# A change to a kernel

A Trainium2 kernel in raw Bass. Each change is traced through the code before it is run; then its result is given, and at the end why.

## The inputs

From the reference program:

~~~python
D_MODEL = 1024
BATCH = 1
SEQ = 256
DEPTH = 2
N_EVEN = (DEPTH + 1) // 2
N_ODD = DEPTH // 2
EPS = 1e-6
GM_GROUPS = 4
GM_CH = D_MODEL // 8
GM_WIDTH = GM_GROUPS * GM_CH
GM_CHUNK = 128
POOL_WINDOWS = (2, 4, 8, 16)
POOL_GROUPS = len(POOL_WINDOWS)
POOL_CH = D_MODEL // 8
POOL_WIDTH = POOL_GROUPS * POOL_CH
POOL_MAXW = max(POOL_WINDOWS)
EVEN_IN = 2 * GM_WIDTH + POOL_WIDTH
EVEN_MIX = GM_WIDTH + POOL_WIDTH
DA_HEADS = D_MODEL // 128
DA_QK_DIM = 64
DA_V_DIM = 2 * DA_QK_DIM
DA_Q_WIDTH = DA_HEADS * 2 * DA_QK_DIM
DA_V_WIDTH = DA_HEADS * DA_V_DIM
ODD_IN = 2 * DA_Q_WIDTH + DA_V_WIDTH
Q_BLOCK = 128
ROPE_THETA = 10000.0
PEER_HEADS = 8
PEER_NKEYS = 128
PEER_EXPERTS = PEER_NKEYS * PEER_NKEYS
PEER_QDIM = 256
PEER_HALF = PEER_QDIM // 2
PEER_TOPK = 16
PEER_TOKEN_BLOCK = 128
DEPTH_2 = 1
N_MEM = 256
D_MIX = D_MODEL
HEAD_DIM = 64
RET_WIDTH = D_MIX // 2
RWKV_WIDTH = D_MIX - RET_WIDTH
RET_HEADS = RET_WIDTH // HEAD_DIM
RWKV_HEADS = RWKV_WIDTH // HEAD_DIM
def setup_inputs(seed=0):
    out = dict(first_inputs(seed))
    for name, value in second_inputs(seed + 1).items():
        if name != "x":
            out[name + "_2"] = value
    return out
def setup_inputs(seed=0):
    import zlib
    import numpy as np
    out = dict(_drawn_inputs(seed))
    spreads = {}
    factors = {'norm_mix': 3.981,
     'norm_ffn': 3.41,
     'ev_g_v': 8.0,
     'ev_b_s': 7.454,
     'ev_pool_scale': 6.049,
     'od_lam_q1': 8.0,
     'od_g_sub': 7.06,
     'ret_gn_w_2': 2.876,
     'ret_gn_b_2': 7.042,
     'rwkv_w_up_2': 8.0,
     'rwkv_a0_2': 3.865,
     'rwkv_a_up_2': 3.745,
     'rwkv_k_k_2': 3.352,
     'rwkv_k_a_2': 2.755,
     'rwkv_gn_w_2': 3.26,
     'rwkv_gn_b_2': 7.379,
     'norm_xattn_2': 8.0,
     'norm_mem_2': 7.089,
     'norm_mlp_2': 5.928}
    for name, (base, spread) in spreads.items():
        noise = np.random.default_rng([zlib.crc32(name.encode()), seed]).standard_normal(out[name].shape)
        drawn = base * np.exp(spread * noise) if base else spread * noise
        out[name] = __import__('jax').numpy.asarray(drawn.astype(out[name].dtype))
    for name, factor in factors.items():
        out[name] = (out[name] * factor).astype(out[name].dtype)
    return out
~~~

## The kernel

This version passes the check below. Parts that the changes do not touch are left out, as marked.

~~~python
import math
import numpy as np
import concourse.bass as bass
from concourse import mybir
F32 = mybir.dt.float32
F32R = mybir.dt.float32r
I32 = mybir.dt.int32
U32 = mybir.dt.uint32
ALU = mybir.AluOpType
ACT = mybir.ActivationFunctionType
AX_X = mybir.AxisListType.X
P = 128
# ... lines 13 to 15 left out
TT = T // P
BANK = 512
RING = 4
HEADS, TOPK, KEYS = 8, 16, 128
# ... lines 20 to 23 left out
LOWEST = -3.0e38
# ... lines 25 to 29 left out
def shape_constants():
# ... lines 31 to 42 left out
    parts = [
        ("ident", eye), ("ones", np.ones((P, P))), ("half_ones", same_half), ("rot", rot),
        ("iota", np.tile(p, (P, 1))), ("iota16", np.tile(np.arange(16), (P, 1))),
# ... lines 46 to 50 left out
    at = 0
# ... lines 52 to 60 left out
    diag = np.where(t <= s, 0.0, LOWEST).astype(np.float32)
# ... lines 62 to 75 left out
    before = (s < t) & chunk_same
# ... lines 77 to 87 left out
        self.sem = nc.alloc_semaphore(name)
# ... lines 89 to 105 left out
class Picks:
    def __init__(self, sb):
        self.top = sb("pick_top", [P, TT, 2, TOPK])
        self.at = sb("pick_at", [P, TT, 2, TOPK], U32)
        self.at_f = sb("pick_at_f", [P, TT, 2, TOPK])
        self.sums = sb("pick_sums", [P, TT, TOPK, TOPK])
        self.best = sb("pick_best", [P, TT, TOPK])
        self.place = sb("pick_place", [P, TT, TOPK], U32)
        self.digit = sb("pick_digit", [P, 2, TT, TOPK], U32)
        self.digit_f = sb("pick_digit_f", [P, 2, TT, TOPK])
        self.chosen = sb("pick_chosen", [P, 2, TT, HEADS * TOPK])
        self.expo = sb("pick_expo", [P, TT, HEADS, TOPK])
        self.total = sb("pick_total", [P, TT * HEADS])
        self.by_pick = sb("by_pick", [P, 3, T])
SCORES_AT = 112 * T
class Core:
    def __init__(self, nc, dram):
# ... lines 123 to 151 left out
        self.pick = Picks(sb)
# ... lines 153 to 160 left out
    def c(self, name):
        a, b = CONST[name]
        return self.const[:, a:b]
# ... lines 164 to 167 left out
        for _ in range(count):
# ... lines 169 to 173 left out
    def load_tile(self, sp, seg, n, slot):
        sp.wait_ge(self.sig("tiles_used").sem, n + (seg.first + 1))
        sp.dma_start(self.raw[:, slot, :], seg.tiles[n]).then_inc(self.sig(f"slot{slot}_loaded").sem, 16)
    def first_tiles(self, sp, k):
        if k < len(self.segments):
            for slot in range(RING):
                self.load_tile(sp, self.segments[k], slot, slot)
    def stream(self, sp, seg, k):
        if seg.count > RING:
            with sp.Fori(1, seg.count // RING) as g:
                for slot in range(RING):
                    self.load_tile(sp, seg, g * RING + slot, slot)
# ... lines 186 to 190 left out
    def make_high(self, act, seg, n, slot):
        act.wait_ge(self.sig(f"slot{slot}_loaded").sem, n * (16 // RING) + 16 * (seg.first // RING + 1))
        self.nc.scalar.activation(self.high[:, slot, :], self.raw[:, slot, :], ACT.Identity) \
            .then_inc(self.sig("high_ready").sem, 1)
    def make_low(self, eng, seg, n, slot):
        eng.wait_ge(self.sig("high_ready").sem, n + (seg.first + slot + 1))
        eng.tensor_tensor(self.low[:, slot, :], self.raw[:, slot, :], self.high[:, slot, :].bitcast(F32), ALU.subtract) \
            .then_inc(self.sig(f"low{slot}_ready").sem, 1)
    def wait_turn(self, pe, seg, turn, slot):
        pe.wait_ge(self.sig(f"low{slot}_ready").sem, turn + (seg.first // RING + 1))
    def first_parts(self, eng, kind):
        seg = self.segments[self.next_segment]
        for slot in range(RING - 1):
            if kind == "high":
                self.make_high(eng, seg, 0, slot)
            elif slot % 2 == (kind == "odd lows"):
                self.make_low(eng, seg, 0, slot)
    def paced(self, eng, seg, per_turn, ahead, make, finish, every=1, prepared=False):
        turns = seg.count // per_turn
        if not prepared:
            for n in range(ahead):
                make(0, n)
        def turn(i, last):
            for t in range(per_turn):
                if (t + 1) % every == 0:
                    finish(i, t)
                if not (last and t + ahead >= per_turn):
                    make(i, t + ahead)
# ... lines 219 to 222 left out
    def norm(self, src, gain, shift, scaled, dst=None):
# ... lines 224 to 227 left out
        sums = self.bank[4][:, 0:T]
# ... lines 229 to 231 left out
        def low(eng, k):
            eng.wait_ge(rounded.sem, rounded.at(k + 1))
            high = self.h_high[:, k, :].bitcast(F32)
            if shift is None:
                eng.tensor_tensor(self.h_low[:, k, :], scaled[:, k, :], high, ALU.subtract)
            else:
                eng.scalar_tensor_tensor(out=self.h_low[:, k, :], in0=scaled[:, k, :], scalar=shift[:, k:k + 1], in1=high,
                                         op0=ALU.add, op1=ALU.subtract)
        with nc.Block() as block:
# ... lines 241 to 260 left out
            def _(pe):
                for k in (0, 1, 5, 6, 7, 2, 3, 4):
# ... lines 263 to 268 left out
                    mm = nc.tensor.matmul(sums, self.c("ones"), scaled[:, k, :], start=(k == 0), stop=(k == 4))
# ... lines 270 to 272 left out
            def _(act):
# ... lines 274 to 277 left out
                nc.scalar.activation(root, sums, ACT.Sqrt, bias=self.c("eps"), scale=1.0 / D).then_inc(rooted.sem, 1)
# ... lines 279 to 285 left out
                def _(pool):
                    self.first_parts(pool, "odd lows")
                    for k in pool_lows:
                        low(pool, k)
# ... lines 290 to 294 left out
    def split(self, src, high, low):
        nc, rounded = self.nc, self.sig("norm_rounded")
        pairs = src.shape[1] // 2
        with nc.Block() as block:
            @block.scalar
            def _(act):
                self.first_parts(act, "high")
                for n in range(pairs):
                    nc.scalar.activation(high[:, 2 * n:2 * n + 2, :], src[:, 2 * n:2 * n + 2, :], ACT.Identity).then_inc(rounded.sem, 1)
            @block.vector
            def _(dve):
                self.first_parts(dve, "even lows")
                for n in range(pairs):
                    dve.wait_ge(rounded.sem, rounded.at(n + 1))
                    nc.vector.tensor_tensor(low[:, 2 * n:2 * n + 2, :], src[:, 2 * n:2 * n + 2, :],
                                            high[:, 2 * n:2 * n + 2, :].bitcast(F32), ALU.subtract)
            @block.gpsimd
            def _(pool):
                self.first_parts(pool, "odd lows")
            @block.tensor
            def _(pe):
                self.keep_warm(3)
        rounded.close(pairs)
    def product(self, out, slot, rhs, k, start, stop):
        high, low = self.high[:, slot, k * P:(k + 1) * P], self.low[:, slot, k * P:(k + 1) * P]
# ... lines 320 to 324 left out
    def linear(self, engine, take, groups=1, rhs=None, loads=()):
# ... lines 326 to 328 left out
        seg, k = self.take_segment()
        blocks = seg.count // groups
        per_turn = RING * groups
        with nc.Block() as block:
            @block.sync
            def _(sp):
                for dst, name in loads:
                    sp.dma_start(dst, self.dram[name]).then_inc(loaded.sem, 16)
                self.stream(sp, seg, k)
                if loads:
                    sp.wait_ge(loaded.sem, loaded.at(16 * len(loads)))
            @block.tensor
            def _(pe):
                with pe.Fori(0, blocks // RING) as turn:
                    for b in range(RING):
                        pe.wait_ge(free.sem, turn * RING + free.at(b + 1 - RING))
                        for g in range(groups):
                            slot = (b * groups + g) % RING
                            pe.wait_ge(sig(f"low{slot}_ready").sem,
                                       turn * groups + ((b * groups + g) // RING + seg.first // RING + 1))
                            for c in range(KB):
                                x = (rhs_high[:, g * KB + c, :], rhs_low[:, g * KB + c, :])
                                mm = self.product(self.bank[b][:, 0:T], slot, x, c, g + c == 0, g == groups - 1 and c == KB - 1)
# ... lines 352 to 360 left out
            def make_low(eng, slots):
                def make(i, t):
                    if t % RING in slots:
                        self.make_low(eng, seg, i * per_turn + (t - t % RING), t % RING)
                return make
            nothing = lambda i, t: None
            @block.scalar
            def _(act):
                self.paced(act, seg, per_turn, RING - 1, make_high(act), take_out(act) if engine == "scalar" else nothing, groups,
                           prepared=True)
            @block.vector
            def _(dve):
                self.paced(dve, seg, per_turn, RING - 1, make_low(dve, (0, 2)), take_out(dve) if engine == "vector" else nothing, groups,
                           prepared=True)
            @block.gpsimd
            def _(pool):
                self.paced(pool, seg, per_turn, RING - 1, make_low(pool, (1, 3)), nothing, prepared=True)
# ... lines 378 to 414 left out
        link(nc.vector.scalar_tensor_tensor(out=core.gain[:, 2 * layer + which, :], in0=scale, scalar=1.0,
                                            in1=core.col(f"{name}{layer}"), op0=ALU.add, op1=ALU.mult))
def setup(core):
# ... lines 418 to 433 left out
    with nc.Block() as block:
        @block.sync
        def _(sp):
            with sp.Fori(0, chunks // 4) as turn:
                for b in range(4):
                    sp.wait_ge(used.sem, turn * 4 + used.at(b + 1))
                    sp.dma_start(buffers[b], tiles[turn * 4 + b]).then_inc(sig(f"chunk{b}_loaded").sem, 16)
            core.first_tiles(sp, 0)
# ... lines 442 to 473 left out
        def _(dve):
# ... lines 475 to 484 left out
            def angles(which, quarter):
# ... lines 486 to 490 left out
                link(nc.vector.tensor_scalar(turns, turns, ROUND, None, ALU.subtract))
# ... lines 492 to 500 left out
            def partial(n):
# ... lines 502 to 505 left out
                link(nc.vector.tensor_tensor(weighed, last, core.silu[:].unsqueeze(2).to_broadcast([P, KB, P]), ALU.mult))
                nc.vector.tensor_reduce(partials[:, n % 2, :], weighed.rearrange("p c n -> p n c"), AX_X, ALU.add) \
# ... lines 508 to 534 left out
    for n, block in enumerate(src):
# ... lines 536 to 538 left out
def token_major(core, jobs):
# ... lines 540 to 542 left out
    for src, dst in jobs:
        blocks = src.shape[1]
        for t in range(TT):
# ... lines 546 to 549 left out
        def _(pe):
            for n, (src, dst, t, b) in enumerate(groups):
                if n >= 4:
                    pe.wait_ge(kept.sem, kept.at(n - 3))
                transposes(core, pe, [src[:, b + i, t * P:(t + 1) * P] for i in range(4)], [core.bank[n % 4]], turned)
        @block.scalar
        def _(act):
            for n, (src, dst, t, b) in enumerate(groups):
                act.wait_ge(turned.sem, turned.at(n + 1))
                nc.scalar.activation(dst[:, t, b * P:(b + 4) * P], core.bank[n % 4][:], ACT.Identity).then_inc(kept.sem, 1)
    turned.close(len(groups))
    kept.close(len(groups))
def even_mixer(core):
# ... lines 563 to 578 left out
    with nc.Block() as block:
        @block.sync
        def _(sp):
            n[0] = core.load(sp, [(spatial, "ev_w_s"), (bias, "ev_b_s"), (inv_count, "inv_count"),
                                    (w_pool, "ev_w_pool"), (mask, "even_mask")])
# ... lines 584 to 596 left out
        def _(act):
            nc.scalar.activation(v, v, ACT.Gelu).then_inc(gelus.sem, 1)
            nc.scalar.activation(u, u, ACT.Gelu)
            act.wait_ge(vars_.sem, vars_.at(1))
            nc.scalar.activation(root, var, ACT.Sqrt, bias=core.c("eps"), scale=1.0 / 512).then_inc(rooted.sem, 1)
        @block.vector
        def _(dve):
            link = Chain(step, dve)
            dve.wait_ge(means.sem, means.at(1))
            link(nc.vector.scalar_tensor_tensor(out=centred, in0=mean.unsqueeze(1).to_broadcast(wide), scalar=-1.0 / 512,
# ... lines 607 to 619 left out
            link(nc.vector.tensor_tensor(pooled, pooled, p, ALU.subtract))
            link(nc.vector.tensor_tensor(spatial, spatial, mask.unsqueeze(1).to_broadcast([P, 4, P]), ALU.mult))
            dve.wait_ge(rooted.sem, rooted.at(1))
            link(nc.vector.reciprocal(root, root))
            link(nc.vector.tensor_tensor(centred, centred, root.unsqueeze(1).to_broadcast(wide), ALU.mult))
# ... lines 625 to 631 left out
    with nc.Block() as block:
        @block.tensor
        def _(pe):
            for t in range(TT):
                for g in range(4):
                    mm = nc.tensor.matmul(core.bank[t][:, g * P:(g + 1) * P], tokens[:, t, g * P:(g + 1) * P],
                                          spatial[:, g, :], start=True, stop=True)
                mm.then_inc(mixed.sem, 1)
            for g in range(4):
                mm = nc.tensor.matmul(core.bank[4 + g][:, 0:T], w_pool[:, g, :], pooled[:, g, :], start=True, stop=True)
                mm.then_inc(pools.sem, 1)
        @block.vector
        def _(dve):
            link = Chain(step, dve)
            for t in range(TT):
# ... lines 647 to 652 left out
            step.used = link.n
        @block.scalar
        def _(act):
            for g in range(4):
                act.wait_ge(pools.sem, pools.at(g + 1))
                nc.scalar.activation(cat[:, 4 + g, :], core.bank[4 + g][:, 0:T], ACT.Identity, scale=core.col("ev_pool_scale", g))
    step.close(step.used)
    mixed.close(TT)
    pools.close(4)
    core.split(cat, core.h_high, core.h_low)
    core.linear("vector", core.add_to_x(lambda n: core.mod[:, 0, bass.ds(n + 2 * KB, 1)]))
def mixer_norm(core, layer):
    core.norm(core.x, core.gain[:, 2 * layer, :], core.mod[:, layer, 0:KB], view(core.arena, 0, 8, T))
def ffn_norm(core, layer):
    core.norm(core.x, core.gain[:, 2 * layer + 1, :], core.mod[:, layer, 3 * KB:4 * KB], view(core.arena, 0, 8, T))
def peer_queries(core, layer):
    nc, sig, A = core.nc, core.sig, core.arena
    queries, keys = view(A, 0, 16, T), view(A, 4096, 16, KEYS)
    core.linear("scalar", core.copy_to(queries), loads=[(A[:, 4096:4096 + 16 * KEYS], f"peer_keys{layer}")])
    scored, kept = sig("keys_scored"), sig("key_scores_kept")
    with nc.Block() as block:
        @block.tensor
        def _(pe):
            for g in range(TT * 4):
                t, first = g // 4, (g % 4) * 4
                if g >= 4:
                    pe.wait_ge(kept.sem, kept.at(g - 3))
                for q in range(4):
                    mm = nc.tensor.matmul(core.bank[g % 4][:, q * KEYS:(q + 1) * KEYS],
                                          queries[:, first + q, t * P:(t + 1) * P], keys[:, first + q, :],
                                          start=True, stop=True)
                mm.then_inc(scored.sem, 1)
        @block.scalar
        def _(act):
            for g in range(TT * 4):
                act.wait_ge(scored.sem, scored.at(g + 1))
                nc.scalar.activation(core.arena[:, SCORES_AT + g * BANK:SCORES_AT + (g + 1) * BANK], core.bank[g % 4][:], ACT.Identity) \
                    .then_inc(kept.sem, 1)
            core.first_parts(act, "high")
        @block.vector
        def _(dve):
            core.first_parts(dve, "even lows")
        @block.gpsimd
        def _(pool):
# ... lines 697 to 702 stand in the diff
    seg, k = core.take_segment()
# ... lines 704 to 710 stand in the diff
        def _(sp):
            core.stream(sp, seg, k)
        @block.tensor
        def _(pe):
            with pe.Fori(0, P // RING) as turn:
                for slot in range(RING):
                    pe.wait_ge(free.sem, turn * RING + free.at(slot + 1 - RING))
                    core.wait_turn(pe, seg, turn, slot)
                    for c in range(KB):
# ... lines 720 to 729 stand in the diff
                core.make_high(act, seg, i * RING + (t - t % RING), t % RING)
            def gelu(i, t):
                act.wait_ge(used.sem, i * RING + (seg.first + RING + t + 1))
                nc.scalar.activation(acts[:, i * RING + t, :], core.bank[t][:, 0:T], ACT.Gelu).then_inc(free.sem, 1)
            with act.Fori(0, safe) as i:
                for t in range(RING):
                    gelu(i, t)
                    high(i, t + RING - 1)
            act.wait_ge(picked.sem, picked.at(1))
            for i in range(safe, P // RING):
                for t in range(RING):
                    gelu(i, t)
                    if i * RING + t + RING - 1 < P:
                        high(i, t + RING - 1)
# ... lines 744 to 800 stand in the diff
    picked.close(1)
    free.close(P)
def peer_gates(core, layer):
    nc, sig, b = core.nc, core.sig, core.pick
    exped, gated, turned, step = sig("gates_exped"), sig("gates_ready"), sig("turned"), sig("dve_step")
    gates = b.expo[:].rearrange("p t h k -> p (t h) k")
    total = b.total[:]
    with nc.Block() as block:
        @block.scalar
        def _(act):
            nc.scalar.activation(b.expo[:], b.expo[:], ACT.Exp).then_inc(exped.sem, 1)
        @block.vector
        def _(dve):
            link = Chain(step, dve)
            dve.wait_ge(exped.sem, exped.at(1))
            link(nc.vector.tensor_reduce(total, gates, AX_X, ALU.add))
            link(nc.vector.reciprocal(total, total))
            nc.vector.tensor_tensor(gates, gates, total.unsqueeze(2).to_broadcast([P, TT * HEADS, TOPK]), ALU.mult) \
                .then_inc(gated.sem, 1)
            step.used = link.n
            for n in range(3):
                dve.wait_ge(turned.sem, turned.at(n + 1))
                nc.vector.tensor_copy(b.by_pick[:, n, :], core.bank[n][:, 0:T])
        @block.tensor
        def _(pe):
            for n in range(3):
                if n == 2:
                    core.keep_warm(3)
                    pe.wait_ge(gated.sem, gated.at(1))
                    src = [b.expo[:, t].rearrange("p h k -> p (h k)") for t in range(TT)]
                else:
                    src = [b.chosen[:, n, t, :] for t in range(TT)]
                transposes(core, pe, src, [core.bank[n]], turned)
    step.close(step.used)
    turned.close(3)
    exped.close(1)
    gated.close(1)
def peer_weigh(core, layer):
    nc, sig, b = core.nc, core.sig, core.pick
    seconds, firsts, spread, taken = (sig(n) for n in ("seconds_ready", "firsts_ready", "gates_spread", "gates_taken"))
    differ, distant, step = sig("differences_ready"), sig("distances_ready"), sig("dve_step")
    acts = view(core.arena, 0, P, T)
    first, second, gate = (b.by_pick[:, n, :] for n in range(3))
    turns, groups = T // 16, 4
    hot_first, hot_second = view(core.scratch, 0, 16, P), view(core.scratch, 2048, 16, P)
    group = lambda hot, g: hot[:, 4 * g:4 * g + 4, :]
    iota = core.c("iota")
# ... lines 848 to 857 left out
    with nc.Block() as block:
        if beside:
            @block.sync
            def _(sp):
                with sp.Fori(0, turns) as turn:
                    for n in range(3):
                        sp.wait_ge(used[n].sem, turn + used[n].at(1))
                        sp.dma_start(blocks[n], core.dram["ada_w1"][turn * 3 + n]).then_inc(sig(f"next_block{n}_loaded").sem, 16)
        @block.gpsimd
        def _(pool):
            with pool.Fori(0, turns) as turn:
                for g in range(groups):
                    pool.wait_ge(spread.sem, turn * groups + spread.at(g + 1))
                    mine = first[:, bass.ds(turn * 16 + 4 * g, 4)].unsqueeze(2).to_broadcast([P, 4, P])
                    nc.gpsimd.tensor_tensor(group(hot_first, g), iota.unsqueeze(1).to_broadcast([P, 4, P]), mine, ALU.subtract) \
                        .then_inc(differ.sem, 1)
# ... lines 874 to 895 left out
        def _(dve):
# ... lines 897 to 900 left out
            def onehots(turn, g):
                dve.wait_ge(spread.sem, turn * groups + spread.at(g + 1))
                for u in range(4):
                    token = turn * 16 + 4 * g + u
                    i = nc.vector.tensor_scalar(group(hot_second, g)[:, u, :], iota, second[:, bass.ds(token, 1)],
                                                gate[:, bass.ds(token, 1)], ALU.is_equal, ALU.mult)
# ... lines 907 to 948 left out
    for s in (seconds, firsts, spread, taken, differ, distant):
        s.close(turns * groups)
def peer_output(core, layer):
    nc, sig = core.nc, core.sig
    used, summed, rounded, split = sig("tiles_used"), sig("experts_summed"), sig("act_rounded"), sig("act_split")
    seg, k = core.take_segment()
    acts = view(core.arena, 0, P, T)
    out = [core.bank[4 + d // 2][:, (d % 2) * T:(d % 2 + 1) * T] for d in range(KB)]
    with nc.Block() as block:
        @block.sync
        def _(sp):
            core.stream(sp, seg, k)
        @block.tensor
        def _(pe):
            for d in range(4):
                nc.tensor.matmul(core.bank[4 + d][:], core.c("zeros"), core.const[:, 0:BANK], start=True, stop=False,
                                 skip_group_check=True)
            with pe.Fori(0, P // RING) as turn:
                for slot in range(RING):
                    core.wait_turn(pe, seg, turn, slot)
                    pe.wait_ge(split.sem, turn * RING + split.at(slot + 1))
                    x = (core.act_high[:, slot, :], core.act_low[:, slot, :])
                    for d in range(KB):
                        mm = core.product(out[d], slot, x, d, False, False)
                    mm.then_inc(used.sem, 1)
            for d in range(4):
                mm = nc.tensor.matmul(core.bank[4 + d][:], core.c("zeros"), core.const[:, 0:BANK], start=False, stop=True,
                                      skip_group_check=True)
            mm.then_inc(summed.sem, 1)
        def high(act):
            def make(i, t):
                core.make_high(act, seg, i * RING + (t - t % RING), t % RING)
                nc.scalar.activation(core.act_high[:, t % RING, :], acts[:, i * RING + t, :], ACT.Identity).then_inc(rounded.sem, 1)
            return make
        @block.scalar
        def _(act):
            def pace(i, t):
                act.wait_ge(used.sem, i * RING + (seg.first + RING + t + 1))
            core.paced(act, seg, RING, RING - 1, high(act), pace)
        @block.vector
        def _(dve):
            def make(i, t):
                dve.wait_ge(rounded.sem, i * RING + rounded.at(t + 1))
# ... lines 992 to 1009 stand in the diff
def peer(core, layer):
    ffn_norm(core, layer)
    peer_queries(core, layer)
    peer_scores(core, layer)
    peer_gates(core, layer)
    peer_weigh(core, layer)
    peer_output(core, layer)
def rope(core, src, dst, pairs, cos, sin):
    nc, sig = core.nc, core.sig
    swapped, taken, straight = sig("halves_swapped"), sig("halves_taken"), sig("straight_ready")
    step = sig("dve_step")
    two = [P, 2, T]
    cosb, sinb = (a.unsqueeze(1).to_broadcast(two) for a in (cos, sin))
    side = core.scratch[:, 0:4 * BANK].rearrange("p (b n t) -> p b n t", b=4, n=2)
    with nc.Block() as block:
        @block.tensor
        def _(pe):
            for n in range(pairs):
                if n >= 4:
                    pe.wait_ge(taken.sem, taken.at(n - 3))
                nc.tensor.matmul(core.bank[n % 4][:], core.c("rot"), src[:, 2 * n:2 * n + 2, :], start=True, stop=True) \
                    .then_inc(swapped.sem, 1)
            core.keep_warm(2)
        @block.gpsimd
        def _(pool):
            for n in range(pairs):
                nc.gpsimd.tensor_tensor(dst[:, 2 * n:2 * n + 2, :], src[:, 2 * n:2 * n + 2, :], cosb, ALU.mult) \
                    .then_inc(straight.sem, 1)
        @block.vector
        def _(dve):
            link = Chain(step, dve)
            for n in range(pairs):
                dve.wait_ge(swapped.sem, swapped.at(n + 1))
                i = nc.vector.tensor_tensor(side[:, n % 4], core.bank[n % 4][:].rearrange("p (n t) -> p n t", n=2), sinb, ALU.mult)
                i.then_inc(taken.sem, 1)
                dve.wait_ge(taken.sem, taken.at(n + 1))
                dve.wait_ge(straight.sem, straight.at(n + 1))
                part = dst[:, 2 * n:2 * n + 2, :]
                nc.vector.tensor_tensor(part, part, side[:, n % 4], ALU.add)
            step.used = link.n
    step.close(step.used)
    for s in (swapped, taken, straight):
        s.close(pairs)
def block_rms(core, src, blocks, ones, count, eps, squares, root, centre=None):
# ... lines 1054 to 1071 left out
        def _(act):
            for n in range(banks):
                act.wait_ge(summed.sem, summed.at(n + 1))
                nc.scalar.activation(root_f[:, n * BANK:(n + 1) * BANK], core.bank[4 + n][:], ACT.Ln, bias=eps,
                                     scale=1.0 / count).then_inc(logged.sem, 1)
            act.wait_ge(logged.sem, logged.at(banks))
            nc.scalar.activation(root_f, root_f, ACT.Exp, scale=-0.5)
# ... lines 1079 to 1096 left out
def odd_mixer(core):
# ... lines 1098 to 1104 left out
    peak, total, minus_lam = A[:, 22144:22152], A[:, 22152:22160], A[:, 22160:22164]
# ... lines 1106 to 1110 left out
    with nc.Block() as block:
        @block.tensor
        def _(pe):
            core.keep_warm(3)
        @block.vector
        def _(dve):
            link = Chain(step, dve)
            for i in range(2):
                link(nc.vector.tensor_tensor(product, lam[:, 2 * i], lam[:, 2 * i + 1], ALU.mult))
                link(nc.vector.tensor_reduce(minus_lam[:, i:i + 1], product, AX_X, ALU.add))
            nc.vector.tensor_scalar(gain, core.col("od_g_sub"), 1.0 - LAM_INIT, None, ALU.mult).then_inc(sig("lam_summed").sem, 1)
            dve.wait_ge(act_step.sem, act_step.at(1))
            link(nc.vector.tensor_tensor(minus_lam[:, 3:4], minus_lam[:, 1:2], minus_lam[:, 0:1], ALU.subtract))
            link(nc.vector.tensor_scalar(minus_lam[:, 3:4], minus_lam[:, 3:4], LAM_INIT, None, ALU.subtract))
            step.used = link.n
        @block.scalar
        def _(act):
            act.wait_ge(sig("lam_summed").sem, sig("lam_summed").at(1))
            nc.scalar.activation(minus_lam[:, 0:2], minus_lam[:, 0:2], ACT.Exp).then_inc(act_step.sem, 1)
# ... lines 1130 to 1136 left out
    sums = lambda h, m, i: of(total, h, m, i)
    minus_peak = lambda h, m, i: of(peak, h, m, i)
    span = (slice(0, P), slice(P, 3 * P))
    with nc.Block() as block:
        @block.tensor
        def _(pe):
            def scores(h):
# ... lines 1144 to 1151 left out
            scores(0)
            scores(1)
            for h in range(HEADS):
                if h + 2 < HEADS:
                    scores(h + 2)
# ... lines 1157 to 1173 left out
        def _(dve):
            link = Chain(step, dve)
            def peaks(h):
# ... lines 1177 to 1186 left out
                nc.vector.tensor_reduce(mine[:, 0:2], s[:, :, 0:P], AX_X, ALU.max)
                link(nc.vector.tensor_reduce(mine[:, 2:4], s[:, :, P:3 * P], AX_X, ALU.max))
                nc.vector.tensor_scalar(mine, mine, -1.0, None, ALU.mult).then_inc(peaked.sem, 1)
            peaks(0)
            for h in range(HEADS):
                if h + 1 < HEADS:
# ... lines 1193 to 1195 left out
                mine = total[:, 4 * (h % 2):4 * (h % 2) + 4]
                link(nc.vector.reciprocal(mine, mine))
                for i in range(2):
                    j = nc.vector.tensor_tensor(sums(h, 1, i), sums(h, 1, i), minus_lam[:, 3:4], ALU.mult)
                link(j)
                for i in range(2):
                    j = nc.vector.tensor_scalar(s[:, 1, span[i]], s[:, 1, span[i]], sums(h, 1, i), None, ALU.mult)
# ... lines 1203 to 1205 left out
                for i in range(2):
                    j = nc.vector.scalar_tensor_tensor(out=combined[:, h % 2, span[i]], in0=s[:, 0, span[i]], scalar=sums(h, 0, i),
# ... lines 1208 to 1211 left out
        def _(act):
            for h in range(HEADS + 1):
                if h < HEADS:
                    act.wait_ge(peaked.sem, peaked.at(h + 1))
                    s = probs[:, h % 2]
                    for m in range(2):
                        for i in range(2):
                            j = nc.scalar.activation(s[:, m, span[i]], s[:, m, span[i]], ACT.Exp, bias=minus_peak(h, m, i),
                                                     accum_out=sums(h, m, i))
# ... lines 1221 to 1224 left out
                if h < HEADS:
# ... lines 1226 to 1229 left out
    for s in (scored, peaked, exped, weighed, flipped, kept, mixed, scored_taken, mixed_taken):
        s.close(HEADS)
# ... lines 1232 to 1234 left out
        def _(dve):
            nc.vector.scalar_tensor_tensor(out=o, in0=o, scalar=gain, in1=root, op0=ALU.mult, op1=ALU.mult)
# ... lines 1237 to 1239 left out
    core.norm(core.x, core.col(gain), None, view(core.arena, 0, 8, T), dst=core.x)
# ... lines 1241 to 1246 left out
def retention(core):
    nc, sig, A = core.nc, core.sig, core.arena
    proj, turned, tokens = view(A, 0, 31, T), view(A, 10496, 8, T), view(A, 12544, 2, 4 * P)
    decay, scores = view(A, 13568, 8, 3 * P), view(A, 16640, 8, 3 * P)
# ... lines 1251 to 1262 left out
    with nc.Block() as block:
        @block.sync
        def _(sp):
            n[0] = core.load(sp, [(A[:, 13568:13568 + 8 * 384], "decay")] + later)
        @block.gpsimd
        def _(pool):
            pool.wait_ge(differ.sem, differ.at(4))
            for b in on_pool:
                i = nc.gpsimd.tensor_scalar(rows(shift, b), rows(shift, b), mu(b), None, ALU.mult)
            i.then_inc(scaled.sem, 1)
            pool.wait_ge(scaled.sem, scaled.at(1))
            for b in on_pool:
                nc.gpsimd.tensor_tensor(rows(p, b), rows(p, b), rows(shift, b), ALU.add)
        @block.tensor
        def _(pe):
# ... lines 1278 to 1284 left out
            for h in range(8):
# ... lines 1286 to 1288 left out
                nc.tensor.matmul(out[:, 0:T], tokens[:, 0, h * 64:(h + 1) * 64], scores[:, h, 0:T], start=True, stop=False,
                                 skip_group_check=True)
                nc.tensor.matmul(out[:, P:T], tokens[:, 1, h * 64:(h + 1) * 64], scores[:, h, T:3 * P], start=False, stop=True,
                                 skip_group_check=True).then_inc(mixed.sem, 1)
        @block.vector
        def _(dve):
            for blocks, channels in ((slice(0, 14), slice(0, P)), (slice(14, 15), slice(0, 32))):
                before, d = p[channels, blocks], shift[channels, blocks]
                nc.vector.tensor_tensor(d[:, :, 1:T], before[:, :, 0:T - 1], before[:, :, 1:T], ALU.subtract).then_inc(differ.sem, 1)
# ... lines 1298 to 1300 left out
            for h in range(8):
# ... lines 1302 to 1304 left out
                nc.vector.tensor_tensor(scores[:, h, :], core.bank[h % 4][:, 0:3 * P], decay[:, h, :], ALU.mult) \
                    .then_inc(decayed.sem, 1)
        @block.scalar
        def _(act):
            for b in range(4):
                act.wait_ge(mixed.sem, mixed.at(2 * b + 2))
                nc.scalar.activation(y[:, b, :], core.bank[4 + b][:, 0:T], ACT.Identity)
# ... lines 1312 to 1321 left out
        def _(pe):
            core.keep_warm(3)
        @block.scalar
        def _(act):
            nc.scalar.activation(squares, proj[:, 12:16], ACT.Silu).then_inc(gated.sem, 1)
        @block.vector
        def _(dve):
            link = Chain(step, dve)
            link(nc.vector.tensor_tensor(centred, centred, root, ALU.mult))
            link(scaled_and_shifted(core, centred, centred, "ret_gn_w_2", "ret_gn_b_2"))
            dve.wait_ge(gated.sem, gated.at(1))
            nc.vector.tensor_tensor(cat[:, 0:4], centred, squares, ALU.mult)
            step.used = link.n
    step.close(step.used)
    gated.close(1)
def rwkv(core):
# ... lines 1338 to 1347 left out
    hidden, sums = sig("hidden_ready"), sig("low_rank_ready")
    with nc.Block() as block:
        @block.scalar
        def _(act):
# ... lines 1352 to 1354 left out
            for b in range(4):
                act.wait_ge(sums.sem, sums.at(b + 1))
# ... lines 1357 to 1360 left out
        def _(pe):
            core.keep_warm(2)
            pe.wait_ge(hidden.sem, hidden.at(1))
            for b in range(4):
# ... lines 1365 to 1368 left out
                nc.tensor.matmul(core.bank[b][:, T:2 * T], g_up_tail[:, c], proj[0:32, 30], start=False, stop=True) \
                    .then_inc(sums.sem, 1)
        @block.vector
        def _(dve):
            for b in range(4):
                nc.vector.tensor_scalar(kk[:, b, :], k[:, b, :], core.col("rwkv_k_k_2", b), None, ALU.mult)
    hidden.close(1)
    sums.close(4)
# ... lines 1377 to 1382 left out
    with nc.Block() as block:
        @block.sync
        def _(sp):
            cols[0] = core.load(sp, [(reset, "reset")])
        @block.vector
        def _(dve):
# ... lines 1389 to 1399 left out
            for b in range(4):
                i = nc.vector.tensor_scalar(squares[:, b, :], a[:, b, :], 1.0, core.col("rwkv_k_a_2", b), ALU.subtract, ALU.mult)
# ... lines 1402 to 1406 left out
        def _(pe):
            pe.wait_ge(squared.sem, squared.at(1))
            for i in range(2):
                mm = nc.tensor.matmul(core.bank[i][:], core.c("half_ones"), flat(squares)[:, i * BANK:(i + 1) * BANK], start=True, stop=True)
            mm.then_inc(summed.sem, 1)
            core.keep_warm(7)
        @block.scalar
        def _(act):
            for i in range(2):
                part = flat(norm)[:, i * BANK:(i + 1) * BANK]
                act.wait_ge(bounded.sem, bounded.at(i + 1))
                nc.scalar.activation(part, part, ACT.Ln).then_inc(logged.sem, 1)
            act.wait_ge(logged.sem, logged.at(2))
            nc.scalar.activation(norm, norm, ACT.Exp, scale=-0.5).then_inc(rooted.sem, 1)
# ... lines 1421 to 1425 left out
    upto, before, inverse, rest = area(7), area(8), area(9), area(10)
# ... lines 1427 to 1430 left out
    with nc.Block() as block:
        @block.tensor
        def _(pe):
            core.keep_warm(12)
        @block.vector
        def _(dve):
            link = Chain(step, dve)
            link(nc.vector.tensor_tensor(before, decay_sum, decay_log, ALU.subtract))
            last = chunks(decay_sum)[:, :, CHUNK - 1:CHUNK].to_broadcast([P, 16, CHUNK])
            nc.vector.tensor_tensor(chunks(rest), last, chunks(decay_sum), ALU.subtract).then_inc(exped.sem, 1)
# ... lines 1441 to 1454 left out
        def _(act):
            act.wait_ge(exped.sem, exped.at(1))
            for dst, src, scale in ((upto, decay_sum, 1.0), (before, before, 1.0), (inverse, decay_sum, -1.0), (rest, rest, 1.0)):
                nc.scalar.activation(dst, src, ACT.Exp, scale=scale).then_inc(exped.sem, 1)
# ... lines 1459 to 1474 left out
    def tile(t):
# ... lines 1476 to 1478 left out
        mask = lambda i: masks[:, i, :].unsqueeze(1).to_broadcast([P, 4, P])
# ... lines 1480 to 1483 left out
            def _(pe):
                for n, (left, right, _, _) in enumerate(kinds):
                    for g in range(2):
                        for h in range(g, 8, 2):
                            mm = nc.tensor.matmul(core.bank[2 * n + g][:, (h // 2) * P:(h // 2 + 1) * P], left[half(h), h // 2, tk],
                                                  right[half(h), h // 2, tk], start=True, stop=True)
                        mm.then_inc(full.sem, 1)
            @block.vector
            def _(dve):
                for n, (_, _, dst, which) in enumerate(kinds):
                    for g in range(2):
                        dve.wait_ge(full.sem, full.at(2 * n + g + 1))
                        nc.vector.tensor_tensor(dst[:, g:8:2, :], bank4(2 * n + g), mask(which), ALU.mult)
            @block.gpsimd
            def _(pool):
                for g in range(8):
                    nc.gpsimd.tensor_copy(inv[:, g, :], core.c("ident"))
                    nc.gpsimd.tensor_copy(inv_T[:, g, :], core.c("ident"))
# ... lines 1502 to 1596 left out
    for t in range(TT):
# ... lines 1598 to 1635 left out
        def _(pe):
            for i in range(2):
                mm = nc.tensor.matmul(core.bank[i][:], core.c("half_ones"), flat(bonus_terms)[:, i * BANK:(i + 1) * BANK],
                                      start=True, stop=True)
            mm.then_inc(full.sem, 1)
            core.keep_warm(5)
# ... lines 1642 to 1662 left out
def cross_attention(core):
# ... lines 1664 to 1677 left out
    with nc.Block() as block:
        @block.tensor
        def _(pe):
            def scores(h):
# ... lines 1682 to 1688 left out
            scores(0)
            for h in range(4):
                if h + 1 < 4:
                    scores(h + 1)
# ... lines 1693 to 1710 left out
        def _(dve):
            link = Chain(step, dve)
            for h in range(4):
                dve.wait_ge(scored.sem, scored.at(h + 1))
                link(nc.vector.tensor_reduce(small[:, 0:2], core.bank[h % 2][:].rearrange("p (i m) -> p i m", i=2), AX_X, ALU.max))
# ... lines 1716 to 1776 left out
        at = COLS_AT[0]
# ... lines 1778 to 1850 left out
        def _(sp):
            sp.dma_start(out, core.x[:]).then_inc(stored.sem, 16)
            sp.wait_ge(stored.sem, 16)
def program(nc, dram, out, steps=STEPS, source=None):
    core = Core(nc, dram)
    for name in SEGMENTS:
        core.add_segment(name)
    for _, step in steps:
# ... lines 1859 to 1877 left out
~~~

## The check

Each version is built for the chip and then run in the instruction-level simulator with its race detector on. The run must end, and the outputs must be finite and agree with the reference within bounds. A version can fail by a data race, a semaphore race, a deadlock, NaN or inf, wrong values, a read of memory that it has not written, or a refusal by the build. The simulator fills memory that was never written with NaN and refuses most reads of bytes that still belong to an earlier tile.

## Change 1, to the kernel above

~~~diff
--- before.py
+++ after.py
@@ -697,6 +697,76 @@
             core.first_parts(pool, "odd lows")
     scored.close(8)
     kept.close(8)
+PICK_STEPS = 16
+PICKED_BY = 104
+def pick_experts(core, link, scores):
+    nc, b = core.nc, core.pick
+    sums = lambda t: b.sums[:, t].rearrange("p a b -> p (a b)")
+    iota = core.c("iota16").unsqueeze(1).to_broadcast([P, 16, 16])
+    for h in range(HEADS):
+        sets = [(t, s, scores[:, t, h, s, :], b.top[:, t, s]) for t in range(TT) for s in range(2)]
+        for t, s, keys, top in sets:
+            i = nc.vector.max(top[:, 0:8], keys)
+        link(i)
+        yield
+        for t, s, keys, top in sets:
+            nc.vector.max_index(b.at[:, t, s, 0:8], top[:, 0:8], keys)
+        yield
+        for t, s, keys, top in sets:
+            i = nc.vector.match_replace(keys, top[:, 0:8], keys, LOWEST)
+        link(i)
+        yield
+        for t, s, keys, top in sets:
+            i = nc.vector.max(top[:, 8:16], keys)
+        link(i)
+        yield
+        for t, s, keys, top in sets:
+            nc.vector.max_index(b.at[:, t, s, 8:16], top[:, 8:16], keys)
+        yield
+        for t in range(TT):
+            i = nc.vector.tensor_tensor(b.sums[:, t], b.top[:, t, 0, :].unsqueeze(2).to_broadcast([P, 16, 16]),
+                                        b.top[:, t, 1, :].unsqueeze(1).to_broadcast([P, 16, 16]), ALU.add)
+        link(i)
+        nc.vector.tensor_copy(b.at_f[:], b.at[:])
+        yield
+        for t in range(TT):
+            i = nc.vector.max(b.best[:, t, 0:8], sums(t))
+        link(i)
+        yield
+        for t in range(TT):
+            nc.vector.max_index(b.place[:, t, 0:8], b.best[:, t, 0:8], sums(t))
+        yield
+        for t in range(TT):
+            i = nc.vector.match_replace(sums(t), b.best[:, t, 0:8], sums(t), LOWEST)
+        link(i)
+        yield
+        for t in range(TT):
+            i = nc.vector.max(b.best[:, t, 8:16], sums(t))
+        link(i)
+        yield
+        for t in range(TT):
+            i = nc.vector.max_index(b.place[:, t, 8:16], b.best[:, t, 8:16], sums(t))
+        nc.vector.tensor_tensor(b.expo[:, :, h, :], b.best[:], b.best[:, :, 0:1].to_broadcast([P, TT, 16]), ALU.subtract)
+        link(i)
+        yield
+        nc.vector.tensor_scalar(b.digit[:, 0], b.place[:], 4, None, ALU.logical_shift_right)
+        link(nc.vector.tensor_scalar(b.digit[:, 1], b.place[:], 15, None, ALU.bitwise_and))
+        link(nc.vector.tensor_copy(b.digit_f[:], b.digit[:]))
+        yield
+        for s in range(2):
+            for t in range(TT):
+                i = nc.vector.tensor_tensor(b.sums[:, t], b.digit_f[:, s, t, :].unsqueeze(2).to_broadcast([P, 16, 16]),
+                                            iota, ALU.is_equal)
+            link(i)
+            yield
+            for t in range(TT):
+                i = nc.vector.tensor_tensor(b.sums[:, t], b.sums[:, t],
+                                            b.at_f[:, t, s, :].unsqueeze(1).to_broadcast([P, 16, 16]), ALU.mult)
+            link(i)
+            for t in range(TT):
+                i = nc.vector.tensor_reduce(b.chosen[:, s, t, h * TOPK:(h + 1) * TOPK], b.sums[:, t], AX_X, ALU.add)
+            link(i)
+            yield
 def peer_scores(core, layer):
     nc, sig = core.nc, core.sig
     used, free, step, picked = sig("tiles_used"), sig("bank_free"), sig("dve_step"), sig("experts_picked")
@@ -704,7 +774,6 @@
     acts = view(core.arena, 0, P, T)
     scores = core.arena[:, SCORES_AT:SCORES_AT + 4096].rearrange("p (t h s n) -> p t h s n", t=TT, h=HEADS, s=2)
     b = core.pick
-    sums = lambda t: b.sums[:, t].rearrange("p a b -> p (a b)")
     safe = SCORES_AT // T // RING
     with nc.Block() as block:
         @block.sync
@@ -720,10 +789,6 @@
                         mm = core.product(core.bank[slot][:, 0:T], slot, (core.h_high[:, c, :], core.h_low[:, c, :]), c,
                                           c == 0, c == KB - 1)
                     mm.then_inc(used.sem, 1)
-        @block.gpsimd
-        def _(pool):
-            core.paced(pool, seg, RING, RING - 1, lambda i, t: core.make_low(pool, seg, i * RING + (t - t % RING), t % RING),
-                       lambda i, t: None, prepared=True)
         @block.scalar
         def _(act):
             def high(i, t):
@@ -744,57 +809,13 @@
         @block.vector
         def _(dve):
             link = Chain(step, dve)
-            for h in range(HEADS):
-                sets = [(t, s, scores[:, t, h, s, :], b.top[:, t, s]) for t in range(TT) for s in range(2)]
-                for t, s, keys, top in sets:
-                    i = nc.vector.max(top[:, 0:8], keys)
-                link(i)
-                for t, s, keys, top in sets:
-                    i = nc.vector.max_index(b.at[:, t, s, 0:8], top[:, 0:8], keys)
-                for t, s, keys, top in sets:
-                    i = nc.vector.match_replace(keys, top[:, 0:8], keys, LOWEST)
-                link(i)
-                for t, s, keys, top in sets:
-                    i = nc.vector.max(top[:, 8:16], keys)
-                link(i)
-                for t, s, keys, top in sets:
-                    i = nc.vector.max_index(b.at[:, t, s, 8:16], top[:, 8:16], keys)
-                for t in range(TT):
-                    i = nc.vector.tensor_tensor(b.sums[:, t], b.top[:, t, 0, :].unsqueeze(2).to_broadcast([P, 16, 16]),
-                                                b.top[:, t, 1, :].unsqueeze(1).to_broadcast([P, 16, 16]), ALU.add)
-                link(i)
-                nc.vector.tensor_copy(b.at_f[:], b.at[:])
-                for t in range(TT):
-                    i = nc.vector.max(b.best[:, t, 0:8], sums(t))
-                link(i)
-                for t in range(TT):
-                    nc.vector.max_index(b.place[:, t, 0:8], b.best[:, t, 0:8], sums(t))
-                for t in range(TT):
-                    i = nc.vector.match_replace(sums(t), b.best[:, t, 0:8], sums(t), LOWEST)
-                link(i)
-                for t in range(TT):
-                    i = nc.vector.max(b.best[:, t, 8:16], sums(t))
-                link(i)
-                for t in range(TT):
-                    i = nc.vector.max_index(b.place[:, t, 8:16], b.best[:, t, 8:16], sums(t))
-                nc.vector.tensor_tensor(b.expo[:, :, h, :], b.best[:], b.best[:, :, 0:1].to_broadcast([P, TT, 16]), ALU.subtract)
-                link(i)
-                nc.vector.tensor_scalar(b.digit[:, 0], b.place[:], 4, None, ALU.logical_shift_right)
-                link(nc.vector.tensor_scalar(b.digit[:, 1], b.place[:], 15, None, ALU.bitwise_and))
-                link(nc.vector.tensor_copy(b.digit_f[:], b.digit[:]))
-                iota = core.c("iota16").unsqueeze(1).to_broadcast([P, 16, 16])
-                for s in range(2):
-                    for t in range(TT):
-                        i = nc.vector.tensor_tensor(b.sums[:, t], b.digit_f[:, s, t, :].unsqueeze(2).to_broadcast([P, 16, 16]),
-                                                    iota, ALU.is_equal)
-                    link(i)
-                    for t in range(TT):
-                        i = nc.vector.tensor_tensor(b.sums[:, t], b.sums[:, t],
-                                                    b.at_f[:, t, s, :].unsqueeze(1).to_broadcast([P, 16, 16]), ALU.mult)
-                    link(i)
-                    for t in range(TT):
-                        i = nc.vector.tensor_reduce(b.chosen[:, s, t, h * TOPK:(h + 1) * TOPK], b.sums[:, t], AX_X, ALU.add)
-                    link(i)
+            picking = pick_experts(core, link, scores)
+            done = 0
+            for n in range(RING - 1, P):
+                core.make_low(dve, seg, n - n % RING, n % RING)
+                while done < HEADS * PICK_STEPS and done * PICKED_BY < n * HEADS * PICK_STEPS:
+                    next(picking)
+                    done += 1
             nc.vector.tensor_copy(b.total[:, 0:1], b.best[:, 0, 0:1]).then_inc(picked.sem, 1)
             step.used = link.n
     step.close(step.used)
@@ -992,18 +1013,11 @@
                 slot = t % RING
                 nc.vector.tensor_tensor(core.act_low[:, slot, :], acts[:, i * RING + t, :], core.act_high[:, slot, :].bitcast(F32),
                                         ALU.subtract).then_inc(split.sem, 1)
-                if slot % 2 == 0:
-                    core.make_low(dve, seg, i * RING + (t - slot), slot)
+                core.make_low(dve, seg, i * RING + (t - slot), slot)
             core.paced(dve, seg, RING, RING - 1, make, lambda i, t: None)
             dve.wait_ge(summed.sem, summed.at(1))
             for d in range(KB):
                 core.add_to_x(lambda n: core.mod[:, layer, 5 * KB + n:5 * KB + n + 1])(d, out[d])
-        @block.gpsimd
-        def _(pool):
-            def make(i, t):
-                if t % 2:
-                    core.make_low(pool, seg, i * RING + (t - t % RING), t % RING)
-            core.paced(pool, seg, RING, RING - 1, make, lambda i, t: None)
     summed.close(1)
     rounded.close(P)
     split.close(P)
~~~

### Trace

1. The hunks, in order.
   - Hunk 1 adds `PICK_STEPS = 16`, `PICKED_BY = 104` and the generator `pick_experts`. It holds the old picking code on the Vector engine with a `yield` between parts, and touches `b.top`, `b.at`, `b.at_f`, `b.sums`, `b.best`, `b.place`, `b.digit`, `b.digit_f`, `b.expo`, `b.chosen` and the scores area of the arena.
   - Hunk 2 drops the local `sums` in `peer_scores`.
   - Hunk 3 drops the gpsimd block of `peer_scores`, which made `self.low` for all four slots through `paced`.
   - Hunk 4 replaces the inline picking on the Vector engine by a loop over `n` from 3 to 127 that makes the low part of tile n and then advances the generator. The copy that increments `picked` stays behind the loop.
   - Hunk 5, in `peer_output`, has the Vector engine make all four slots' lows and drops the gpsimd block.

2. Generator length. Does `next(picking)` run off the end? One head yields after max, max_index, match_replace, max, max_index, sums and at_f (6), then max, max_index, match_replace, max, max_index and expo (11), then digits (12), then two per `s` (16). Eight heads give 128, which equals `HEADS * PICK_STEPS`. The loop stops at `done < HEADS * PICK_STEPS`, so the 128th call ends on a yield and no StopIteration is met.

3. Pacing of the picks. The condition is `done * 104 < n * 128`. At n = 3, 384 allows done = 0 to 3, so four steps run. At n = 52, 6656 gives done = 64. At n = 104, 13312 admits done = 127 and then stops at 128. All picking is issued by n = 104, while the loop over lows goes on to n = 127.

4. Names inside the generator. `sums` and `iota` are now local to it, and `scores` is passed as an argument. The remaining printed body of `peer_scores` uses `b.total` and `b.best`, not `sums`. Nothing is left unbound in the printed lines.

5. Dependences inside the picking. Could a yield open a read-after-write? The kept `link(i)` calls stand at the same producers: after each max, each match_replace, sums, the last max_index into `b.place`, the digits, the one-hots, their products with `b.at_f` and the tensor_reduce into `b.chosen`. `make_low` only adds a tensor_tensor on `self.low`, `self.raw` and `self.high`, none of them a picking buffer. The max_index of step 2 is still issued before match_replace overwrites `keys`, as in the former version, which passes. The copy to `at_f` follows `link(i)` of the sums, which were issued after the last max_index. These sequences keep their former edges.

6. Overwriting `low[:, slot]`. Can the Vector engine replace a low that TensorE still reads? For tile n, `make_low` gets `n - n % RING` and slot, so it waits for `high_ready` at seg.first + n + 1. The scalar engine issues the high of tile 4i + t + 3 after `gelu(i, t)`, whose wait covers the use of tile 4i + t. For n = 7 that is gelu(1, 0), the use of tile 4, which is later than tile 3, the former occupant of slot 3. The last-used tile is always n - 3, past n - 4. This hazard is closed by `act.wait_ge(used.sem, ...)`.

7. First trips. `first_parts` in `peer_queries` makes highs 0, 1, 2 on the scalar engine, lows 0 and 2 on the Vector engine and low 1 on gpsimd. The new loop begins at `RING - 1` = 3, so no tile is missed or done twice. Tile 3 needs `high_ready` at seg.first + 4, met by high(0, 3) after gelu(0, 0). TensorE can run tiles 0 to 2 from the prepared parts, so gelu(0, 0) is reached. The start does not stall.

8. A middle trip, n = 60: the wait is seg.first + 61. The scalar engine issues the high of tile 60 as i = 14, t = 1 (14*4 + 1 + 3 = 60), after the use of tile 57. The low of tile 57 was issued by the Vector engine three trips earlier, so the chain advances. Picking between trips only delays it.

9. Late trips. What does the scalar engine wait for besides `used`? `safe = SCORES_AT // T // RING` is 112 * 256 // 256 // 4 = 28. The hardware loop `act.Fori(0, safe)` runs i = 0..27. Its last call is `high(i, t + RING - 1)` with i = 27 and t = 3, so high(27, 6): base 108 + 4, slot 2, tile 114. Together with the three prepared, highs 0..114 are made: 115 increments, so `high_ready` stands at seg.first + 115. The next scalar line is `act.wait_ge(picked.sem, picked.at(1))`, before gelu(28, 0) and before the high of tile 115.

10. Who increments `picked`? The only printed line is `nc.vector.tensor_copy(b.total[:, 0:1], b.best[:, 0, 0:1]).then_inc(picked.sem, 1)`, which stands at the indentation of the `for n` statement, after the whole loop. Before it the Vector engine must issue `make_low` for n = 115. That has `eng.wait_ge(self.sig("high_ready").sem, n + (seg.first + slot + 1))` with n = 112, slot = 3: seg.first + 116.

11. Can anything else raise `high_ready` to seg.first + 116? `make_high` is the only printed incrementer, and it runs on the scalar engine, which is held at `picked`. The highs of the next segment come later still in that engine's queue. The Vector queue is in order, so the copy cannot pass the waiting instruction. The scalar engine waits on the Vector engine, and the Vector engine on the scalar engine. TensorE then waits for `low3_ready` of tile 115 and stops too.

12. Does an early finish of picking at n = 104 help? The picks are complete by then, but no increment of `picked` goes with them. In the former version the lows ran on gpsimd, apart from the picking, so the Vector engine reached the `picked` copy without needing highs beyond 114. The removed block took that independence with it.

13. `peer_output`. `make` waits for `rounded` of the tile, then writes `act_low`, then makes the low for every slot. The scalar `make` issues `make_high` before the rounding, so `high_ready` precedes `rounded`, and nothing there waits on the Vector engine except through TensorE. The first three come unprepared on both engines. For n = 4i + t + 3 the scalar pace covers the use of tile n - 3, so `low` and `act_low` are free. No cycle shows here.

14. Weighing. The generator, buffers, pacing and `peer_output` hold. The cycle between `high_ready` at seg.first + 116 and `picked` is independent of timing and occurs in the first pass through `peer_scores`, before any output is stored. No earlier race was found in the changed lines. The forecast is that the kernel hangs with the scalar engine at the `picked` wait and the Vector engine at the low of tile 115.

Verdict before the run: it deadlocks (chance of passing: 3 in 100).

### Result

The version deadlocked.

~~~text
DeadlockException: Deadlock detected!
simulate(): machine quiescent with 52 timeline(s) still parked — deadlock:
  core 0 I-12865: parked on SemWait { wait: SyncWait { sync_type: semaphore, id: 114, ant_name: Some("tiles_used"), wait_mode: sem_ge_reg, wait_value: None, wait_reg: Some("SP_tmp_2004") }, receive_overhead_ns: 0 }
  core 0 I-2123: parked on SemWait { wait: SyncWait { sync_type: semaphore, id: 140, ant_name: Some("low3_ready"), wait_mode: sem_ge_reg, wait_value: None, wait_reg: Some("PE_tmp_2036") }, receive_overhead_ns: 29 }
~~~

## Trying a fix

Steps 9 to 11 found it. The printed part of the message shows PE parked on `low3_ready`, which tile 115 would raise, and SP on `tiles_used`. A repair can increment `picked` after the 128th picking step but before the low of tile 115; the picks end at n = 104.

~~~diff
--- before.py
+++ after.py
@@ -817,5 +817,6 @@
                     next(picking)
                     done += 1
-            nc.vector.tensor_copy(b.total[:, 0:1], b.best[:, 0, 0:1]).then_inc(picked.sem, 1)
+                    if done == HEADS * PICK_STEPS:
+                        nc.vector.tensor_copy(b.total[:, 0:1], b.best[:, 0, 0:1]).then_inc(picked.sem, 1)
             step.used = link.n
     step.close(step.used)
~~~

The copy is now issued once, after the last `link(i)` at n = 104, where only highs up to tile 104 are needed. The scalar engine then passes `picked` and makes high 115. All score reads precede the copy, so the late gelu writes stay ordered, and `picked.close(1)` still counts one increment. The remaining risk is a fault in `peer_output` or an ordering of lows between engines that the deadlock hid; the printed waits cover both. Chance of passing: 90 in 100.

The patched version passed the check.

The pass confirms that signalling `picked` after the 128th picking step removes the deadlock and that the check finds no further fault; the patched version was not run on a chip. The two printed lines of the deadlock message name neither `picked` nor `high_ready`; that these two waits close the cycle comes from the code, and the patch, which moves only the increment of `picked`, bears it out. The patch cures the fault. It adds no wait and gives up no part of the change. It relies on `PICKED_BY`: at 115 the last pick would fall at n = 115, behind that tile's `make_low`, and the cycle would return.

## Why change 1 failed

A signal that another engine waits for must stand in its queue ahead of any wait that only that engine can satisfy afterwards. This comes from the code and from in-order queues: the Trainium skill's TensorE page calls the Vector and scalar engines strict FIFO. Before the change gpsimd made the lows, so the Vector engine reached the `picked` copy without waiting for later highs. A chip would hang too (not run).

The trace in hindsight. Steps 9 to 11 decided it, and they hold on printed lines only. Step 3's count, 128 picks done by n = 104, is the margin that the patched version uses. Steps 5, 6 and 13 closed doubts about ordering and the reuse of `low`; the patched version keeps those lines and passed, which leaves them standing in the simulator.

To carry over. When work moves from one engine's queue into another's loop, check that no wait inside that loop needs an increment which another engine issues only after it has received a signal that stands behind this wait in the queue; compare the last value produced before that wait with the first value the loop needs beyond it.
